# A change to a kernel

A Trainium2 kernel in Tile. Each change is traced through the code before it is run; then its result is given, and at the end why.

## The inputs

From the reference program:

~~~python
D_MODEL = 1024
BATCH = 1
SEQ = 512
DEPTH = 1
HEAD_DIM = 64
RMS_EPS = 1e-6
NEG_INF = -1e30
ATTN_SCALE = HEAD_DIM ** -0.5
POOL_WIDTH = 512
POOL_GROUPS = 4
POOL_GROUP_DIM = POOL_WIDTH // POOL_GROUPS
POOL_WINDOWS = (2, 4, 8, 16)
SWA_Q_HEADS = 8
SWA_KV_HEADS = 2
SWA_GROUP = SWA_Q_HEADS // SWA_KV_HEADS
SWA_WINDOW = 128
SWA_BLOCK = 128
SWA_WIDTH = SWA_Q_HEADS * HEAD_DIM
SWA_KV_WIDTH = SWA_KV_HEADS * HEAD_DIM
MOBA_HEADS = 8
MOBA_BLOCK = 256
MOBA_TOPK = 3
MOBA_Q_CHUNK = 64
MOBA_WIDTH = MOBA_HEADS * HEAD_DIM
N_BRANCH = 3
IN_SIZES = (POOL_WIDTH, POOL_WIDTH,
            SWA_WIDTH, SWA_KV_WIDTH, SWA_KV_WIDTH, SWA_WIDTH,
            MOBA_WIDTH, MOBA_WIDTH, MOBA_WIDTH, MOBA_WIDTH,
            N_BRANCH * D_MODEL)
IN_WIDTH = sum(IN_SIZES)
kernel_name = "hybrid_pool_swa_moba_gated_merge"
_drawn_inputs = setup_inputs
def setup_inputs(seed: int = 0) -> dict:
    key = jax.random.key(seed)
    ks = jax.random.split(key, 11)
    nrm = jax.random.normal
    x = nrm(ks[0], (BATCH, SEQ, D_MODEL), jnp.float32)
    norm_g = 1.0 + 0.05 * nrm(ks[1], (DEPTH, D_MODEL), jnp.float32)
    w_in = nrm(ks[2], (DEPTH, D_MODEL, IN_WIDTH), jnp.float32) * D_MODEL ** -0.5
    pool_w = nrm(ks[3], (DEPTH, POOL_GROUPS, POOL_GROUP_DIM, POOL_GROUP_DIM), jnp.float32) * POOL_GROUP_DIM ** -0.5
    pool_scale = 1.0 + 0.1 * nrm(ks[4], (DEPTH, POOL_WIDTH), jnp.float32)
    sink_logits = 0.5 * nrm(ks[5], (DEPTH, SWA_Q_HEADS), jnp.float32)
    w_proj_a = nrm(ks[6], (DEPTH, POOL_WIDTH, D_MODEL), jnp.float32) * POOL_WIDTH ** -0.5
    w_proj_b = nrm(ks[7], (DEPTH, SWA_WIDTH, D_MODEL), jnp.float32) * SWA_WIDTH ** -0.5
    w_proj_c = nrm(ks[8], (DEPTH, MOBA_WIDTH, D_MODEL), jnp.float32) * MOBA_WIDTH ** -0.5
    w_out = nrm(ks[9], (DEPTH, D_MODEL, D_MODEL), jnp.float32) * D_MODEL ** -0.5
    final_norm_g = 1.0 + 0.05 * nrm(ks[10], (D_MODEL,), jnp.float32)
    return {"x": x, "norm_g": norm_g, "w_in": w_in, "pool_w": pool_w, "pool_scale": pool_scale,
            "sink_logits": sink_logits, "w_proj_a": w_proj_a, "w_proj_b": w_proj_b,
            "w_proj_c": w_proj_c, "w_out": w_out, "final_norm_g": final_norm_g}
def setup_inputs(seed=0):
    import zlib
    import numpy as np
    out = dict(_drawn_inputs(seed))
    spreads = {}
    factors = {'sink_logits': 26.121}
    for name, (base, spread) in spreads.items():
        noise = np.random.default_rng([zlib.crc32(name.encode()), seed]).standard_normal(out[name].shape)
        drawn = base * np.exp(spread * noise) if base else spread * noise
        out[name] = __import__('jax').numpy.asarray(drawn.astype(out[name].dtype))
    for name, factor in factors.items():
        out[name] = (out[name] * factor).astype(out[name].dtype)
    return out
~~~

## The kernel

This version passes the check below.

~~~python
from contextlib import ExitStack
import concourse.bass as bass
import concourse.tile as tile
from concourse import mybir
from concourse._compat import with_exitstack
from concourse.masks import make_identity
F32 = mybir.dt.float32
F32R = mybir.dt.float32r
I32 = mybir.dt.int32
AF = mybir.ActivationFunctionType
OP = mybir.AluOpType
P = 128
D = 1024
S = 512
KT = D // P
NT = S // P
HD = 64
NEG = -1e30
BIG = 3e38
EPS = 1e-6
SCALE = HD ** -0.5
WINDOWS = (2, 4, 8, 16)
WIDTHS = (("ax", 512), ("az", 512), ("bq", 512), ("bk", 128), ("bv", 128), ("bz", 512),
          ("cq", 512), ("ck", 512), ("cv", 512), ("cz", 512), ("ga", D), ("gb", D), ("gc", D))
UNITS = ([("cq", i) for i in range(4)] + [("ck", 0), ("ck", 1)] + [("cv", i) for i in range(4)]
         + [("ck", 2), ("ck", 3), ("bk", 0), ("bv", 0)] + [(n, i) for n in ("bq", "ax") for i in range(4)])
PAIRS = [(n, p) for n in ("az", "bz", "cz") for p in range(2)]
LEAD = 2
EARLY = 10
START, STEP = 57, 13
ON_SCALAR = (range(4,12))
SCORE, NORM = (0, 1, 6, 6), 10
TURN_C, TURN_B = (15, 17, 21), (18, 21)
WEIGH = (27, 29)
VTURN, MIX = 12, 22
TAIL = 3
ORDER = (0, 4, 1, 5, 2, 6, 3, 7)
AFTER = 283
SUMS = (118,128,138,148)
def weight_blocks():
    names = list(UNITS) + [(n, 2 * p + f) for n, p in PAIRS for f in range(2)]
    for kind in ("ga", "gb", "gc", "pab", "pc", "wo"):
        names += [(kind, j) for j in range(KT)]
    return [(name, 512 if name[0] == "pc" else 1024) for name in names]
def weight_items():
    def seven(n, p, between=()):
        a, s13, s24, d = (((n, x, p), c) for x, c in (("A", 1024), ("S13", 1024), ("S24", 1024), ("D", 512)))
        return [a, s13, *between, s24, d]
    items = [(u, 1024) for u in UNITS]
    for n, p in PAIRS:
        items += seven(n, p)
    order = [(n, p) for n in "abc" for p in range(4)]
    proj = [(("p" + n, p), 1024) for n, p in order]
    for m, (n, p) in enumerate(order):
        items += seven("g" + n, p, proj[m - LEAD:m - LEAD + 1] if m >= LEAD else ())
    return items + proj[len(proj) - LEAD:] + [(("wo", j), 1024) for j in range(KT)]
@with_exitstack
def trunk(ctx: ExitStack, tc: tile.TileContext, a, out: bass.AP):
    nc = tc.nc
    pool = ctx.enter_context(tc.tile_pool(name="sb", bufs=1))
    psum = ctx.enter_context(tc.tile_pool(name="ps", bufs=2, space=bass.MemoryType.PSUM))
    dram = ctx.enter_context(tc.tile_pool(name="dr", bufs=1, space=bass.MemoryType.DRAM))
    def const(name, shape, dt=F32):
        return pool.tile(shape, dt, name=name, tag=name, bufs=1)
    def t2(dt, name):
        return pool.tile([P, S], dt, name=name, tag="t2", bufs=4)
    def unit(dt, name, shape=(2, S)):
        return pool.tile([P, *shape], dt, name=name, tag="u", bufs=32)
    def halves(dt, name):
        u = unit(dt, name)
        return u[:, 0, :], u[:, 1, :]
    def bank(tag, name):
        return psum.tile([P, 512], F32, name=name, tag=tag, bufs=2)
    row = {name: n for n, (name, _) in enumerate(weight_blocks())}
    items = weight_items()
    index = {name: n for n, (name, _) in enumerate(items)}
    raw_w, w_hi, w_lo = {}, {}, {}
    done = {"load": 0, "split": 0}
    def raw_tile(n):
        raw_w[n] = pool.tile([P, 1024], F32, name=f"wr{n}", tag="wr", bufs=5)
        return raw_w[n]
    def load(m):
        (kind, *part, i), cols = items[m]
        if part == ["S24"]:
            return
        t = raw_tile(m)
        if kind in ("pa", "pb", "pc"):
            r = row["pc" if kind == "pc" else "pab", 2 * i]
            c = slice(512, 1024) if kind == "pb" else slice(0, 512)
            nc.sync.dma_start(t.rearrange("p (b c) -> p b c", b=2),
                              a["w"][r:r + 2, :, c].rearrange("b p c -> p b c"))
            return
        if not part:
            nc.sync.dma_start(t[:, :cols], a["w"][row[kind, i]][:, :cols])
            return
        f1 = row[kind, 2 * i]
        if part == ["A"]:
            nc.sync.dma_start(t, a["w"][f1])
        elif part == ["D"]:
            nc.sync.dma_start(t[:, :512], a["w"][f1 + 1][:, 512:])
        else:
            nc.sync.dma_start(t.rearrange("p (b c) -> p b c", b=2),
                              a["w"][f1:f1 + 2, :, :512].rearrange("b p c -> p b c"))
            nc.gpsimd.dma_start(t, a["w"][f1 + 1], accum_op=OP.add)
    def load_upto(n):
        while done["load"] <= min(n, len(items) - 1):
            load(done["load"])
            done["load"] += 1
    def parts_of(n):
        w_hi[n] = pool.tile([P, 1024], F32R, name=f"wh{n}", tag="wh", bufs=4)
        w_lo[n] = pool.tile([P, 1024], F32R, name=f"wl{n}", tag="wl", bufs=4)
    def split_cols(n, c):
        nc.scalar.copy(w_hi[n][:, c], raw_w[n][:, c])
        (nc.gpsimd if 4 <= n < 8 else nc.vector).tensor_sub(w_lo[n][:, c], raw_w[n][:, c], w_hi[n][:, c].bitcast(F32))
    def split_upto(n):
        while done["split"] <= min(n, len(items) - 1):
            m = done["split"]
            load_upto(m)
            if "S24" in items[m][0]:
                kind, _, p = items[m][0]
                a_, s13 = (index[kind, x, p] for x in ("A", "S13"))
                raw_w[m], s13 = raw_w[a_], raw_w[s13]
                one_, two_ = slice(0, 512), slice(512, 1024)
                nc.vector.tensor_add(raw_w[m][:, one_], raw_w[m][:, one_], s13[:, two_])
                nc.vector.tensor_add(raw_w[m][:, two_], raw_w[m][:, two_], raw_w[m][:, one_])
            parts_of(m)
            split_cols(m, slice(0, items[m][1]))
            done["split"] += 1
            load_upto(m + 4)
    def weights(name, ahead=3):
        n = index[name]
        split_upto(n + ahead)
        return w_hi[n], w_lo[n]
    def split(src, name):
        hi, lo = halves(F32R, name)
        nc.scalar.copy(hi, src)
        nc.vector.tensor_sub(lo, src, hi.bitcast(F32))
        return hi, lo
    def mm3(ps, lh, ll, rh, rl, start, stop, more=False):
        nc.tensor.matmul(ps, lh, rh, start=start, stop=False, skip_group_check=more)
        nc.tensor.matmul(ps, lh, rl, start=False, stop=False, skip_group_check=more)
        nc.tensor.matmul(ps, ll, rh, start=False, stop=stop, skip_group_check=more)
    opening = ctx.enter_context(ExitStack())
    opening.enter_context(tc.manual_schedule())
    one = const("one", [P, 1])
    nc.vector.memset(one, 1.0)
    nc.scalar.sqrt(one, one)
    zero = const("zero", [P, P])
    nc.vector.memset(zero, 0.0)
    warm = bank("T", "ps_warm")
    for n in range(2):
        nc.tensor.matmul(warm, zero, zero[:, 0:1].to_broadcast([P, 512]), start=True, stop=True)
    g_sb = const("g_sb", [P, KT])
    nc.scalar.dma_start(g_sb, a["norm_g"])
    xT = [h for k in range(0, KT, 2) for h in halves(F32, f"xT{k}")]
    for n in range(2):
        raw_tile(n)
    for k in range(KT):
        nc.sync.dma_start(xT[k], a["xT"][:, k, :])
        if k % 2 == 0:
            c = slice(k * P, (k + 2) * P)
            for n in range(2):
                nc.sync.dma_start(raw_w[n][:, c], a["w"][n][:, c])
    done["load"] = 2
    load_upto(3)
    xn = [unit(F32, f"xn{t}", (D,)) for t in range(NT)]
    for t in range(NT):
        nc.sync.dma_start(xn[t], a["x"][t * P:(t + 1) * P, :])
    sink_sb = const("sink_sb", [P, 8])
    nc.gpsimd.dma_start(sink_sb, bass.AP(tensor=a["sink"].tensor, offset=a["sink"].offset, ap=[[0, P], [1, 8]]))
    psc_sb = const("psc_sb", [P, 4])
    nc.gpsimd.dma_start(psc_sb, a["pool_scale"])
    ident = const("ident", [P, P])
    make_identity(nc, ident)
    mask_c = const("mask_c", [P, 512])
    nc.gpsimd.memset(mask_c, 0.0)
    nc.gpsimd.affine_select(out=mask_c[:, 384:], in_=mask_c[:, 384:], compare_op=OP.is_ge, fill=NEG,
                            base=0, pattern=[[-1, P]], channel_multiplier=1)
    mask_s = const("mask_s", [P, 256])
    nc.gpsimd.memset(mask_s, 0.0)
    nc.gpsimd.affine_select(out=mask_s[:, :P], in_=mask_s[:, :P], compare_op=OP.is_gt, fill=NEG,
                            base=0, pattern=[[1, P]], channel_multiplier=-1)
    nc.gpsimd.affine_select(out=mask_s[:, P:], in_=mask_s[:, P:], compare_op=OP.is_ge, fill=NEG,
                            base=0, pattern=[[-1, P]], channel_multiplier=1)
    count = const("count", [P, 16], I32)
    nc.gpsimd.iota(count, pattern=[[1, 16]], base=1, channel_multiplier=0)
    inv_count = const("inv_count", [P, 16])
    nsink = const("nsink", [P, 8])
    xg = []
    for n in range(2):
        parts_of(n)
    first = [bank("big", f"acc{n}") for n in range(2)]
    for k in range(KT):
        hi, lo = halves(F32R, f"xg{k}")
        nc.scalar.activation(hi, xT[k], AF.Copy, scale=g_sb[:, k:k + 1])
        nc.vector.scalar_tensor_tensor(lo, xT[k], g_sb[:, k:k + 1], hi.bitcast(F32),
                                       op0=OP.mult, op1=OP.subtract)
        xg.append((hi, lo))
        if k % 2 == 0:
            for n in range(2):
                split_cols(n, slice(k * P, (k + 2) * P))
        for n in range(2):
            c = slice(k * P, (k + 1) * P)
            mm3(first[n], w_hi[n][:, c], w_lo[n][:, c], hi, lo, k == 0, k == KT - 1)
    nc.vector.tensor_copy(inv_count, count)
    nc.vector.reciprocal(inv_count, inv_count)
    nc.vector.tensor_scalar_mul(nsink, sink_sb, -1.0)
    done["split"] = 2
    small = const("small", [P, 32])
    rstd = const("rstd", [P, NT])
    nscale = const("nscale", [P, NT])
    rstd_bc = const("rstd_bc", [P, S])
    hT, hpair = {}, {}
    def square(t):
        junk = pool.tile([P, 1280], F32, name=f"junk{t}", tag="p", bufs=2)
        nc.scalar.activation(junk[:, :D], xn[t], AF.Square, accum_out=small[:, t:t + 1])
    def norm_rows():
        nc.vector.tensor_scalar(small[:, 4:8], small[:, 0:4], 0.25 / D, 0.25 * EPS, op0=OP.mult, op1=OP.add)
        v, y, z = small[:, 4:8], small[:, 8:12], small[:, 12:16]
        nc.scalar.sqrt(y, v)
        nc.vector.reciprocal(z, y)
        nc.vector.tensor_mul(z, z, v)
        nc.vector.tensor_add(z, z, y)
        nc.vector.reciprocal(rstd, z)
        nc.vector.tensor_scalar_mul(nscale, rstd, -SCALE)
    def norm_bcast():
        ps = bank("T", "ps_bc")
        for t in range(NT):
            nc.tensor.transpose(ps[:, t * P:(t + 1) * P], rstd[:, t:t + 1].to_broadcast([P, P]), ident)
        nc.scalar.copy(rstd_bc, ps)
    def normed(k):
        tmp = t2(F32, f"ht{k}")
        nc.vector.scalar_tensor_tensor(tmp, xT[k], g_sb[:, k:k + 1], rstd_bc, op0=OP.mult, op1=OP.mult)
        i, x = k % 4, k // 4
        if x == 0:
            hpair[i] = unit(F32R, f"hh{i}"), unit(F32R, f"hl{i}")
        hi, lo = (u[:, x, :] for u in hpair[i])
        nc.scalar.copy(hi, tmp)
        hT[k] = hi, lo, tmp
    def normed_rest(k):
        hi, lo, tmp = hT[k]
        nc.vector.tensor_sub(lo, tmp, hi.bitcast(F32))
        hT[k] = hi, lo
    parts, full, both, away = {}, {}, {}, {}
    pw = []
    vt = {}
    def aside(kind, p):
        if (kind, p) not in away:
            away[kind, p] = dram.tile([P, 2, S], F32, name=f"dr{kind}{p}", tag=f"dr{kind}{p}")
        return away[kind, p]
    def back(kind):
        for p in range(2):
            both[kind, p] = unit(F32, f"{kind}{p}")
            nc.sync.dma_start(both[kind, p], away[kind, p])
    def evacuate(u, ps):
        kind, i = u
        if kind == "ck" and UNITS.index(u) < EARLY:
            scaled = t2(F32, f"{kind}{i}s")
            nc.vector.tensor_mul(scaled, ps, rstd_bc)
            ps = scaled
        if kind in ("cq", "ck", "bq", "bk"):
            hi, lo = split(ps, f"{kind}{i}")
            top, low = slice(0, HD), slice(HD, P)
            if kind[1] == "q":
                two = parts[u] = unit(F32R, f"{kind}{i}two")
                moves = ((two, top, 0, hi, top), (two, low, 0, lo, top),
                         (two, low, 1, hi, low), (two, top, 1, lo, low))
            else:
                his, los = parts[u] = unit(F32R, f"{kind}{i}his"), unit(F32R, f"{kind}{i}los")
                moves = [(two, to, side, src, of) for two, src in ((his, hi), (los, lo))
                         for to, side, of in ((top, 0, top), (low, 0, top), (low, 1, low), (top, 1, low))]
            for two, to, side, src, of in moves:
                nc.sync.dma_start(two[to, side, :].bitcast(F32), src[of, :].bitcast(F32))
        else:
            full[u] = t2(F32, f"{kind}{i}")
            nc.scalar.copy(full[u], ps)
            if kind == "ax":
                pool_windows(i)
    def keep_v(t, ps):
        p3 = ps.rearrange("p (h d) -> p h d", h=8)
        vt[t] = unit(F32R, f"v{t}", (8, 2, HD))
        hi, lo = vt[t][:, :, 0, :], vt[t][:, :, 1, :]
        nc.scalar.activation(hi, p3, AF.Copy, scale=rstd[:, t:t + 1])
        nc.vector.scalar_tensor_tensor(lo, p3, rstd[:, t:t + 1], hi.bitcast(F32), op0=OP.mult, op1=OP.subtract)
    def turn_v(u):
        src = full.pop(u)
        ps = bank("T", "ps_v8")
        for t in range(NT):
            nc.tensor.transpose(ps[:, t * P:(t + 1) * P], src[:, t * P:(t + 1) * P], ident)
        p4 = ps.rearrange("p (t h d) -> p t h d", t=NT, h=2)
        vt["b"] = unit(F32R, "vb", (NT, 2, 2, HD))
        for n in range(2):
            hi, lo = vt["b"][:, :, n, 0, :], vt["b"][:, :, n, 1, :]
            nc.scalar.copy(hi, p4[:, :, n, :])
            nc.vector.tensor_sub(lo, p4[:, :, n, :], hi.bitcast(F32))
    def pool_windows(i):
        w = WINDOWS[i]
        x = full.pop(("ax", i))
        cur, n = x, 1
        while n < w:
            nxt = t2(F32, f"xs{i}_{n}")
            nc.gpsimd.tensor_copy(nxt[:, :n], cur[:, :n])
            nc.vector.tensor_add(nxt[:, n:], cur[:, n:], cur[:, :S - n])
            cur, n = nxt, 2 * n
        pooled = t2(F32, f"pooled{i}")
        nc.vector.scalar_tensor_tensor(pooled, cur, 1.0 / w, x, op0=OP.mult, op1=OP.subtract)
        e = w - 1
        nc.vector.tensor_mul(pooled[:, :e], cur[:, :e], inv_count[:, :e])
        nc.vector.tensor_sub(pooled[:, :e], pooled[:, :e], x[:, :e])
        parts["pooled", i] = split(pooled, f"po{i}")
    def pool_weights():
        pw_raw = t2(F32, "pw_raw")
        nc.gpsimd.dma_start(pw_raw, a["pool_w"])
        pw.extend(split(pw_raw, "pw"))
    def pool_mix(i):
        ps = bank("PV", f"ps_mix{i}")
        c = slice(i * P, (i + 1) * P)
        mm3(ps, pw[0][:, c], pw[1][:, c], *parts["pooled", i], True, True)
        o = t2(F32, f"oa{i}")
        nc.scalar.activation(o, ps, AF.Copy, scale=psc_sb[:, i:i + 1])
        nc.sync.dma_start(aside("oa", i // 2)[:, i % 2, :], o)
    heads, exps = {}, []
    class Head:
        pass
    def head(s):
        if s not in heads:
            h = heads[s] = Head()
            h.moba = s < 8
            n = s if h.moba else s - 8
            h.block, h.par = divmod(n, 2)
            h.rows = slice(h.par * HD, (h.par + 1) * HD)
            h.sink = h.block + 4 * h.par
            h.v = (lambda j: vt[j][:, n, :, :]) if h.moba else (lambda j: vt["b"][:, j, h.par, :, :])
            h.q = parts["cq" if h.moba else "bq", h.block]
            h.k = parts[("ck", h.block) if h.moba else ("bk", 0)]
            h.p = pool.tile([P, 1280], F32, name=f"p{s}", tag="p", bufs=2)
            h.st = pool.tile([P, 16], F32, name=f"st{s}", tag="st", bufs=4)
            h.pt, h.o = {}, None
        return heads[s]
    def place(h, i):
        if h.moba:
            return 64 * i * (i + 1), (i + 1) * P, 0
        return 256 * i, P if i == 0 else 256, max(0, i - 1) * P
    def score(s, i):
        h = head(s)
        at, n, k0 = place(h, i)
        wide = max(n, 192)
        ps = bank("S", f"ps_s{s}_{i}")
        qc, kc = slice(i * P, (i + 1) * P), slice(k0, k0 + wide)
        nc.tensor.matmul(ps[:, :wide], h.q[:, h.par, qc], h.k[0][:, h.par, kc], start=True, stop=False)
        nc.tensor.matmul(ps[:, :wide], h.q[:, h.par, qc], h.k[1][:, h.par, kc], start=False, stop=True)
        dst = h.p[:, at:at + n]
        if h.moba:
            mask, scale, least = mask_c[:, 512 - n:], nscale[:, i:i + 1], BIG
        else:
            mask, scale, least = mask_s[:, 256 - n:], -SCALE, nsink[:, h.sink:h.sink + 1]
        nc.vector.tensor_tensor_reduce(out=dst, in0=ps[:, :n], in1=mask, scale=scale, scalar=least,
                                       op0=OP.add, op1=OP.min, accum_out=h.st[:, i:i + 1])
        exps.append(nc.scalar.activation(dst, dst, AF.Exp, bias=h.st[:, i:i + 1], scale=-1.0,
                                         accum_out=h.st[:, 4 + i:5 + i]))
        if i == NT - 1 and not h.moba:
            exps[-1] = nc.scalar.activation(h.st[:, 8:12], h.st[:, 0:4], AF.Exp, bias=sink_sb[:, h.sink:h.sink + 1])
    def normalise(s):
        h = head(s)
        if not h.moba:
            nc.vector.tensor_add(h.st[:, 4:8], h.st[:, 4:8], h.st[:, 8:12])
        nc.vector.reciprocal(h.st[:, 12:16], h.st[:, 4:8])
        for i in range(NT):
            at, n, _ = place(h, i)
            dst = h.p[:, at:at + n]
            if s in ON_SCALAR:
                nc.scalar.activation(dst, dst, AF.Copy, scale=h.st[:, 12 + i:13 + i])
            else:
                nc.vector.tensor_scalar_mul(dst, dst, h.st[:, 12 + i:13 + i])
    def turn(s, b):
        h = head(s)
        if h.moba:
            cells = ([(0, i) for i in range(4)], [(1, i) for i in range(1, 4)],
                     [(2, 2), (2, 3), None, (3, 3)])[b]
        else:
            cells = ([(0, 0), (0, 1), (2, 2), (2, 3)], [(1, 1), (1, 2), None, (3, 3)])[b]
        ps = bank("T", f"ps_t{s}_{b}")
        x, gap = 0, None
        for cell in cells:
            if cell is None:
                gap = x
                x += 64
                continue
            j, i = cell
            at, n, k0 = place(h, i)
            off = at + j * P - k0
            nc.tensor.transpose(ps[:, x:x + P], h.p[:, off:off + P], ident)
            x += P
        hi, lo = halves(F32R, f"pt{s}_{b}")
        if gap is None:
            spans = [slice(0, x)]
        else:
            spans = [slice(0, gap), slice(gap + 64, x)]
            for t in (hi, lo):
                nc.gpsimd.memset(t[:, gap:gap + 64].bitcast(F32), 0.0)
        for c in spans:
            nc.scalar.copy(hi[:, c], ps[:, c])
            nc.vector.tensor_sub(lo[:, c], ps[:, c], hi[:, c].bitcast(F32))
        h.pt[b] = hi, lo
    def weigh(s, half):
        h = head(s)
        if h.moba:
            steps = [(0, 0, 0, 512, 0), (1, 1, 0, 384, 128), (2, 2, 0, 256, 256), (2, 3, 256, 192, 320)]
        else:
            steps = [(0, 0, 0, 256, 0), (0, 2, 256, 256, 256), (1, 1, 0, 256, 128), (1, 3, 256, 192, 320)]
        if h.o is None:
            h.o = bank("PV", f"ps_o{s}")
        for n in (0, 1) if half == 0 else (2, 3):
            b, j, x, w, q0 = steps[n]
            v = h.v(j)
            for e in range(2):
                nc.tensor.matmul(h.o[:, q0:q0 + w], v, h.pt[b][e][:, x:x + w],
                                 start=n == 0 and e == 0, stop=n == 3 and e == 1)
        if half == 1:
            kind = "oc" if h.moba else "ob"
            both_parts = t2(F32, f"op{s}")
            nc.scalar.copy(both_parts, h.o)
            o = aside(kind, h.block // 2)[h.rows, h.block % 2, :]
            nc.sync.dma_start(o, both_parts[:HD, :])
            nc.gpsimd.dma_start(o, both_parts[HD:, :], accum_op=OP.add)
    sums = {}
    def sums_ready(i):
        r = unit(F32, f"r{i}")
        s4 = unit(F32, f"s4{i}", (4, 256))
        nc.vector.tensor_add(r, *(u.bitcast(F32) for u in hpair[i]))
        b11, b21 = r[:, 0, :256], r[:, 1, :256]
        nc.vector.tensor_sub(s4[:, 0:2, :], r[:, 0, :].rearrange("p (a c) -> p a c", a=2), r[:, :, 256:])
        nc.vector.tensor_sub(s4[:, 2, :], s4[:, 1, :], b11)
        nc.vector.tensor_add(s4[:, 3, :], s4[:, 2, :], b21)
        hi, lo = unit(F32R, f"Th{i}", (4, 256)), unit(F32R, f"Tl{i}", (4, 256))
        nc.scalar.copy(hi, s4)
        nc.vector.tensor_sub(lo, s4, hi.bitcast(F32))
        sums[i] = hi, lo
    def rows_part(k0, c):
        return [(hT[k][0][:, c], hT[k][1][:, c]) for k in range(k0, k0 + 4)]
    def seven(n, p, dst, tags, between=None, function=None):
        sn = unit(F32, f"sn{n}{p}", (4, 256))
        left, right = slice(0, 256), slice(256, 512)
        pa, pb, pd = (bank(tag, f"ps_{x}{n}{p}") for tag, x in zip(tags, "abd"))
        def product(ps, part, half, h, start):
            wh, wl = weights((n, part, p))
            for i in range(4):
                c = slice(half * 512 + i * P, half * 512 + (i + 1) * P)
                mm3(ps[:, left], wh[:, c], wl[:, c], *h[i], start and i == 0, i == 3, not start)
                if i % 2 == 1:
                    tick()
            return ps[:, left]
        def total(q):
            return [(sums[i][0][:, q, :], sums[i][1][:, q, :]) for i in range(4)]
        nc.scalar.copy(sn[:, 0, :], product(pa, "A", 0, rows_part(0, left), True))
        nc.scalar.copy(sn[:, 3, :], product(pd, "S13", 0, total(1), True))
        c11 = product(pb, "A", 1, rows_part(4, left), True)
        nc.vector.tensor_add(dst[:, 0, left], c11, sn[:, 0, :])
        if between:
            between(0)
        nc.scalar.copy(sn[:, 1, :], product(pa, "S24", 0, total(2), False))
        if function:
            function(dst[:, 0, left], dst[:, 0, left])
        c21 = product(pd, "D", 0, total(3), False)
        nc.vector.tensor_sub(dst[:, 1, left], c21, sn[:, 1, :])
        nc.scalar.copy(sn[:, 2, :], product(pa, "S13", 1, total(0), False))
        nc.vector.tensor_sub(dst[:, 1, right], sn[:, 3, :], sn[:, 2, :])
        if between:
            between(1)
        c12 = product(pa, "S24", 1, rows_part(4, right), False)
        if function:
            function(dst[:, 1, :], dst[:, 1, :])
            function(dst[:, 0, right], c12, (n, p) == ("gc", 3))
        else:
            nc.scalar.copy(dst[:, 0, right], c12)
    todo = {}
    def at(chunk, f, *args):
        todo.setdefault(chunk, []).append((f, args))
    chunk_of = {u: KT * n for n, u in enumerate(UNITS)}
    for n, c in ((2, 15), (3, 16), (4, 22), (5, 28), (6, 34), (7, 40), (8, 49), (9, 57), (10, 65), (11, 73)):
        at(c, split_upto, n)
    for n, c in ((0, 17), (1, 18)):
        at(c, evacuate, UNITS[n], first[n])
    for t, c in enumerate((19, 21, 23, 25)):
        at(c, square, t)
    at(27, norm_rows)
    at(32, norm_bcast)
    for n, k in enumerate(ORDER):
        at(32 + 3 + 5 * n, normed, k)
        at(32 + 5 + 5 * n, normed_rest, k)
    at(chunk_of["ax", 0], pool_weights)
    for u in UNITS:
        if u[0] == "bv":
            at(chunk_of[u] + VTURN, turn_v, u)
        if u[0] == "ax":
            at(chunk_of[u] + MIX, pool_mix, u[1])
    for s in range(16):
        c = START + STEP * s
        for i, d in enumerate(SCORE):
            at(c + d, score, s, i)
        at(c + NORM, normalise, s)
        for b, d in enumerate(TURN_C if s < 8 else TURN_B):
            at(c + d, turn, s, b)
        for half, d in enumerate(WEIGH):
            at(c + d, weigh, s, half)
    for i2, c in enumerate(SUMS):
        at(c, sums_ready, i2)
    chunk = 15
    def tick():
        nonlocal chunk
        for f, args in todo.pop(chunk, ()):
            f(*args)
        chunk += 1
    tick()
    for n, u in enumerate(UNITS[2:], 2):
        if n == 6:
            opening.close()
        src = xg if n < EARLY else hT
        wh, wl = weights(u, 0 if n < EARLY else 2)
        if u[0] == "cv":
            if u[1] == 0:
                vb = [bank(("big", "PV")[t // 2], f"acc_v{t}") for t in range(NT)]
            for m in range(8):
                k, t = 2 * u[1] + m // 4, m % 4
                tc_, c = slice(t * P, (t + 1) * P), slice(m // 4 * 512, (m // 4 + 1) * 512)
                mm3(vb[t], src[k][0][:, tc_], src[k][1][:, tc_], wh[:, c], wl[:, c], k == 0, k == KT - 1)
                if k == KT - 1:
                    keep_v(t, vb[t])
                tick()
            continue
        ps = bank("big" if n >= 6 else "PV" if n < 4 else "S", f"acc_{u[0]}{u[1]}")
        for m in range(KT):
            k = m if n < EARLY else ORDER[m]
            c = slice(k * P, (k + 1) * P)
            mm3(ps, wh[:, c], wl[:, c], src[k][0], src[k][1], m == 0, m == KT - 1)
            if m == KT - 1:
                evacuate(u, ps)
            tick()
    for n, p in PAIRS:
        z = unit(F32, f"{n}{p}")
        seven(n, p, z, ("big", "PV", "big"))
        nc.sync.dma_start(aside(n, p), z)
    y, merged, ms = {}, {}, {}
    def gated(n):
        with tc.issue_after(exps[-1].ins):
            for p in range(2):
                z = both[n + "z", p]
                nc.scalar.activation(z, z, AF.Silu)
        for i in range(4):
            o, z = (both[kind, i // 2][:, i % 2, :] for kind in ("o" + n, n + "z"))
            nc.vector.tensor_mul(o, o, z)
            y[n, i] = split(o, f"y{n}{i}")
    def sigmoid(out_, in_, last=False):
        ins = nc.scalar.activation(out_, in_, AF.Sigmoid)
        if last:
            with tc.issue_after(ins.ins):
                nc.scalar.sqrt(one, one)
    def project(n, p, sig, f):
        wh, wl = weights(("p" + n, p))
        if n == "a" and f == 0:
            ms[p] = unit(F32, f"m{p}")
        j, m = 2 * p + f, ms[p][:, f, :]
        ps = bank("T", f"ps_p{n}{j}")
        for i in range(4):
            c = slice(f * 512 + i * P, f * 512 + (i + 1) * P)
            mm3(ps, wh[:, c], wl[:, c], *y[n, i], i == 0, i == 3)
            tick()
        if n == "a":
            nc.vector.tensor_mul(m, ps, sig[:, f, :])
        else:
            t = t2(F32, f"t{n}{j}")
            nc.vector.tensor_mul(t, ps, sig[:, f, :])
            nc.vector.tensor_add(m, m, t)
        if n == "c":
            merged[j] = split(m, f"mg{j}")
    def sigmoids():
        with tc.issue_after(exps[-1].ins):
            for sig in early:
                sigmoid(sig, sig)
    early = []
    at(AFTER - 10, back, "az")
    at(AFTER - 10, back, "oa")
    at(AFTER, gated, "a")
    at(AFTER, sigmoids)
    waiting = []
    def between(f):
        if len(waiting) > LEAD:
            project(*waiting[0], f)
            if f == 1:
                n, p, _ = waiting.pop(0)
                if p == 0 and n != "c":
                    back("ob" if n == "a" else "oc")
                    back("bz" if n == "a" else "cz")
                if p == 1 and n != "c":
                    gated("b" if n == "a" else "c")
    for m, (n, p) in enumerate((n, p) for n in "abc" for p in range(4)):
        sig = unit(F32, f"sig{n}{p}")
        if m < LEAD - 1:
            early.append(sig)
        waiting.append((n, p, sig))
        seven("g" + n, p, sig, ("big", "PV", "big" if m < LEAD else "S"), between, None if m < LEAD - 1 else sigmoid)
    while waiting:
        n, p, sig = waiting.pop(0)
        for f in range(2):
            project(n, p, sig, f)
    assert not todo, sorted(todo)
    acc = [unit(F32, f"acc{t}", (D,)) for t in range(NT)]
    for t in range(NT):
        nc.gpsimd.dma_start(acc[t], a["x"][t * P:(t + 1) * P, :])
    fg_sb = halves(F32, "fg")
    for n in range(2):
        nc.gpsimd.dma_start(fg_sb[n], bass.AP(tensor=a["fg"].tensor, offset=a["fg"].offset + n * 512,
                                              ap=[[0, P], [1, 512]]))
    last = list(range(KT - TAIL, KT))
    accs, wo = {}, {}
    prod = {}
    def tail_mm(t, hf, js, lo=0, hi=512):
        tc_, c = slice(t * P, (t + 1) * P), slice(hf * 512 + lo, hf * 512 + hi)
        new = (t, hf, lo) not in accs
        if new:
            accs[t, hf, lo] = bank({0: "S", 1: "PV", 2: "T", 3: "big"}[t] if lo == 0 else "S", f"ps_z{t}{hf}{lo}")
        for n, j in enumerate(js):
            mm3(accs[t, hf, lo][:, :hi - lo], merged[j][0][:, tc_], merged[j][1][:, tc_],
                wo[j][0][:, c], wo[j][1][:, c], new and n == 0, j == (last[0] - 1 if (t, hf) == (3, 1) and j < last[0] else KT - 1))
    for j in range(KT - TAIL):
        wo[j] = weights(("wo", j))
        for t in range(NT):
            for hf in range(2):
                tail_mm(t, hf, [j])
    c31 = slice(512, 1024)
    nc.vector.tensor_add(acc[3][:, c31], acc[3][:, c31], accs.pop((3, 1, 0)))
    for j in last:
        wo[j] = weights(("wo", j))
    ss = const("ss", [P, 48])
    def col(t, n):
        return ss[:, 12 * t + n:12 * t + n + 1]
    def tail_sum(t, hf, part, lo=0, hi=512):
        c = slice(hf * 512 + lo, hf * 512 + hi)
        add = nc.vector.tensor_add(acc[t][:, c], acc[t][:, c], accs[t, hf, lo][:, :hi - lo])
        junk = pool.tile([P, 1280], F32, name=f"sq{t}{part}", tag="p", bufs=2)
        nc.scalar.activation(junk[:, lo:hi], acc[t][:, c], AF.Square, accum_out=col(t, part))
        v = nc.vector.tensor_scalar(col(t, 3 + part), col(t, part), 0.25 / D, 0.25 * EPS if part == 0 else
                                    col(t, 2 + part), op0=OP.mult, op1=OP.add)
        return add, v
    def tail_mul(t, hf, eng, lo=0, hi=512):
        if not prod.get((t, 0)):
            prod[t, 0], prod[t, 1] = halves(F32, f"yo{t}")
        eng.tensor_mul(prod[t, hf][:, lo:hi], acc[t][:, hf * 512 + lo:hf * 512 + hi], fg_sb[hf][:, lo:hi])
    def tail_factor(t, part):
        v, y, z, r = col(t, 3 + part), col(t, 6), col(t, 7), col(t, 8)
        nc.scalar.sqrt(y, v)
        nc.vector.reciprocal(z, y)
        nc.vector.scalar_tensor_tensor(z, z, v, y, op0=OP.mult, op1=OP.add)
        nc.vector.reciprocal(r, z)
    def tail_store(t):
        rows = slice(t * P, (t + 1) * P)
        nc.vector.tensor_scalar_mul(prod[t, 1], prod[t, 1], col(t, 8))
        nc.scalar.activation(prod[t, 0], prod[t, 0], AF.Copy, scale=col(t, 8))
        for hf in (1, 0):
            nc.sync.dma_start(out[rows, hf * 512:(hf + 1) * 512], prod[t, hf])
    for t, hf in ((0, 0), (0, 1), (1, 0), (1, 1)):
        tail_mm(t, hf, last[:-1])
    for t, hf in ((0, 0), (0, 1), (1, 0), (1, 1)):
        tail_mm(t, hf, last[-1:])
        tail_sum(t, hf, hf)
        tail_mul(t, hf, nc.vector if t == 1 else nc.gpsimd)
    tail_mm(2, 0, last)
    tail_sum(2, 0, 0)
    tail_mul(2, 0, nc.gpsimd)
    tail_factor(0, 1)
    tail_factor(1, 1)
    tail_store(0)
    tail_mm(2, 1, last)
    tail_sum(2, 1, 1)
    tail_mul(2, 1, nc.gpsimd)
    tail_store(1)
    tail_factor(2, 1)
    tail_mm(3, 0, last)
    tail_sum(3, 0, 0)
    tail_mm(3, 1, last, 0, 256)
    tail_sum(3, 1, 1, 0, 256)
    tail_mm(3, 1, last, 256, 512)
    add, v = tail_sum(3, 1, 2, 256, 512)
    tail_store(2)
    tail_mul(3, 0, nc.gpsimd)
    with tc.issue_after(add.ins):
        tail_mul(3, 1, nc.vector, 0, 256)
    with tc.issue_after(v.ins):
        tail_mul(3, 1, nc.vector, 256, 512)
    tail_factor(3, 2)
    tail_store(3)
def _layout(x, norm_g, w_in, pool_w, pool_scale, sink_logits, w_proj_a, w_proj_b, w_proj_c, w_out,
            final_norm_g):
    import numpy as np
    f = lambda v: np.asarray(v)
    x, w_in, w_out = f(x)[0], f(w_in)[0], f(w_out)[0]
    cols, o = {}, 0
    for n, width in WIDTHS:
        cols[n] = w_in[:, o:o + width]
        o += width
    def pairs(v, axis):
        s = list(v.shape)
        s[axis:axis + 1] = [2, 4, HD]
        return np.swapaxes(v.reshape(s), axis, axis + 1).reshape(v.shape)
    cols["bq"], cols["bz"] = pairs(cols["bq"], 1), pairs(cols["bz"], 1)
    proj = {"a": f(w_proj_a)[0], "b": pairs(f(w_proj_b)[0], 0), "c": f(w_proj_c)[0]}
    def block(w, j):
        k = w.shape[0] // P
        return w[:, j * P:(j + 1) * P].reshape(k, P, P).transpose(1, 0, 2).reshape(P, k * P)
    blocks = weight_blocks()
    w = np.zeros((len(blocks), P, 1024), x.dtype)
    for n, ((kind, j), width) in enumerate(blocks):
        if kind == "pab":
            w[n, :, :512], w[n, :, 512:] = block(proj["a"], j), block(proj["b"], j)
        elif kind == "pc":
            w[n, :, :512] = block(proj["c"], j)
        elif kind == "wo":
            w[n] = w_out[j * P:(j + 1) * P, :]
        elif kind == "cv":
            w[n] = cols[kind][2 * j * P:2 * (j + 1) * P].reshape(2, P, 512).transpose(1, 0, 2).reshape(P, 1024)
        else:
            w[n] = block(cols[kind], j)
    return {
        "x": x,
        "xT": x.T.reshape(KT, P, S).transpose(1, 0, 2),
        "norm_g": f(norm_g)[0].reshape(KT, P).T,
        "w": w,
        "pool_w": f(pool_w)[0].transpose(1, 0, 2).reshape(P, 512),
        "pool_scale": f(pool_scale)[0].reshape(4, P).T,
        "sink": f(sink_logits)[0],
        "fg": f(final_norm_g),
    }
def kernel(**inputs):
    import numpy as _np
    import concourse.bacc as _bacc
    import concourse.tile as _tile
    from concourse import mybir as _mybir
    from concourse.bass_utils import run_bass_kernel_spmd as _run
    nc = _bacc.Bacc("TRN2", target_bir_lowering=False, num_devices=1)
    arrays, args = {}, {}
    for name, v in _layout(**inputs).items():
        v = _np.ascontiguousarray(v)
        arrays[f"in_{name}"] = v
        args[name] = nc.dram_tensor(f"in_{name}", v.shape, _mybir.dt.from_np(v.dtype), kind="ExternalInput").ap()
    out = nc.dram_tensor("out_0", (S, D), _mybir.dt.float32, kind="ExternalOutput").ap()
    with _tile.TileContext(nc) as tc:
        trunk(tc, args, out)
    r = _run(nc, [arrays], core_ids=[0])
    return r.results[0]["out_0"].reshape(1, S, D)
~~~

## The check

Each version is built for the chip and then run in the instruction-level simulator with its race detector on. The run must end, and the outputs must be finite and agree with the reference within bounds. A version can fail by a data race, a semaphore race, a deadlock, NaN or inf, wrong values, a read of memory that it has not written, or a refusal by the build. The simulator fills memory that was never written with NaN and refuses most reads of bytes that still belong to an earlier tile. Tile gives a tile its slot at its first write; tiles of one tag take their slots in the order in which the code first writes them, while other ready work may be reordered; a deadlock over slots is found when the kernel is built. The race detector takes semaphore waits and drains, with what follows from them, as order. Queue order serves between TensorE's matmuls and transposes, except in the row-tile case below; on another engine it does not order a compute instruction's write after an earlier compute instruction's read, whatever the distance. It also counts as data races, when nothing orders them, two engines on one PSUM bank and 32-partition quadrant, reads included; two matmuls from different row tiles of one tiling mode into one bank and quadrant; and two Pool instructions in which different Q7 cores both read or both write the same 16 partitions, the cores being counted from each operand's start partition. A wait on an engine's compute instruction covers its earlier compute instructions. Most reads of SBUF or PSUM bytes last written under another tensor's name are refused, padding included.

## Change 1, to the kernel above

~~~diff
--- before.py
+++ after.py
@@ -65,7 +65,7 @@
     def t2(dt, name):
         return pool.tile([P, S], dt, name=name, tag="t2", bufs=4)
     def unit(dt, name, shape=(2, S)):
-        return pool.tile([P, *shape], dt, name=name, tag="u", bufs=32)
+        return pool.tile([P, *shape], dt, name=name, tag="u", bufs=29)
     def halves(dt, name):
         u = unit(dt, name)
         return u[:, 0, :], u[:, 1, :]
@@ -77,12 +77,10 @@
     raw_w, w_hi, w_lo = {}, {}, {}
     done = {"load": 0, "split": 0}
     def raw_tile(n):
-        raw_w[n] = pool.tile([P, 1024], F32, name=f"wr{n}", tag="wr", bufs=5)
+        raw_w[n] = pool.tile([P, 1024], F32, name=f"wr{n}", tag="wr", bufs=8)
         return raw_w[n]
     def load(m):
         (kind, *part, i), cols = items[m]
-        if part == ["S24"]:
-            return
         t = raw_tile(m)
         if kind in ("pa", "pb", "pc"):
             r = row["pc" if kind == "pc" else "pab", 2 * i]
@@ -96,6 +94,12 @@
         f1 = row[kind, 2 * i]
         if part == ["A"]:
             nc.sync.dma_start(t, a["w"][f1])
+        elif part == ["S24"]:
+            nc.sync.dma_start(t, a["w"][f1])
+            nc.gpsimd.dma_start(t[:, 512:], a["w"][f1][:, :512], accum_op=OP.add)
+            s1 = raw_w[index[kind, "S13", i]][:, 512:]
+            for half in range(2):
+                nc.gpsimd.dma_start(t[:, half * 512:(half + 1) * 512], s1, accum_op=OP.add)
         elif part == ["D"]:
             nc.sync.dma_start(t[:, :512], a["w"][f1 + 1][:, 512:])
         else:
@@ -116,17 +120,10 @@
         while done["split"] <= min(n, len(items) - 1):
             m = done["split"]
             load_upto(m)
-            if "S24" in items[m][0]:
-                kind, _, p = items[m][0]
-                a_, s13 = (index[kind, x, p] for x in ("A", "S13"))
-                raw_w[m], s13 = raw_w[a_], raw_w[s13]
-                one_, two_ = slice(0, 512), slice(512, 1024)
-                nc.vector.tensor_add(raw_w[m][:, one_], raw_w[m][:, one_], s13[:, two_])
-                nc.vector.tensor_add(raw_w[m][:, two_], raw_w[m][:, two_], raw_w[m][:, one_])
             parts_of(m)
             split_cols(m, slice(0, items[m][1]))
             done["split"] += 1
-            load_upto(m + 4)
+            load_upto(m + 8)
     def weights(name, ahead=3):
         n = index[name]
         split_upto(n + ahead)
~~~

### Trace

1. The diff, in order.
 - `unit`: tag `u` goes from 32 to 29 slots of 4096 B.
 - `raw_tile`: tag `wr` goes from 5 to 8 slots of 4096 B.
 - `load`: "S24" items no longer return early. They take a `wr` tile and get one sync DMA and three accumulating Pool DMAs, one from DRAM and two from the "S13" tile.
 - `split_upto`: the two VectorE adds that rewrote the "A" tile go, and the look-ahead becomes `load_upto(m + 8)`.

2. Space. `u` gives back 3 * 4096 = 12288 B per partition and `wr` takes 3 * 4096 = 12288 B. The total is unchanged, so space raises no refusal.

3. Is S24 still the same value? Let f1 = [A1, A2] and f1+1 = [B1, B2].
 - S13 is [A1+B1, B1+B2].
 - The old adds gave one = A1+B1+B2 and two = A2+A1+B1+B2.
 - The new DMAs give [A1, A2], then [A1, A1+A2], then B1+B2 added to each half, which is the same pair.
 - `raw_w[index[kind, "S13", i]]` exists by then, because `seven` lists S13 before S24.
 - The values hold up to rounding.

4. Are the accumulates legal and ordered?
 - The Trainium skill's DMA page ties accumulation to the GpSimd queue, and all three are on `nc.gpsimd`. It also says that accumulates to the same bytes need the earlier one's semaphore.
 - Both the destination and `s1` are pool tiles, so Tile sees write after write on `t` and read after write on S13, and it generates the waits.
 - The removed adds took their waits on the "A" tile with them. No later line writes that tile, so nothing needs those waits.

5. Does `wr` wedge at look-ahead 8?
 - After m = 2 is split, loads run to item 10. Items 8, 9 and 10 need the slots of items 0, 1 and 2, all split by then.
 - In the middle, S13 at s and S24 at s+1 or s+2 are both loaded before item s+8 asks for S13's slot.
 - At the end, `min(n, len(items) - 1)` stops the loop. This part closes.

6. Tag `u` is the reduced one. Does its population fit in 29? Early trips, with tiles still needed counted in code order:
 - The opening holds xT 4, xn 4 and xg 8 = 16.
 - At chunk 95: hh/hl 8, v 4, cq1-3 3, ck1 and ck2 4, new ck3 with its temporary 3, and head 1's pt 3 = 25.
 - At chunk 135: hh/hl 8, v 4, cq3 1, ck3 2, bk 2, vb 1, bq0-1 2, Th/Tl 4, pt 3, and bq2 with its temporary 2 = 29, an exact fit.

7. From chunk 143 the code order passes 29: at 143, 27 lasting tiles + 2 pt + 1 temporary = 30. Does that block for ever?
 - `weigh(5, 0)` reads only pt tiles already written, so it may run ahead and free both.
 - At 148 head 7's scores may run ahead and free cq3 and ck3.
 - From 150 a single pt or pooled tile cycles at a time. The n = 0 matmuls of `weigh` need only `pt[0]`, and `pool_mix` frees a pooled tile once its matmuls reach a PV bank.
 - The 32-slot version also exceeds its count here: 28 lasting + pw + pt 3 + r and s4 = 34. Reordering of independent work closes this stretch.

8. The gate phase, with lasting tiles `hpair` 8 and `sums` 8 = 16. `rows_part` and `total` read them through gc3, so none goes early.
 - After `project("a", 0)`, `back("ob")` and `back("bz")` bring in 4 tiles.
 - Live: 16 + sig a1, a2 (2) + y a (4) + ms0 (1) + both (4) = 27.

9. m = 3 (ga3): `sn` makes 28, sig a3 29, and `between(0)` wants ms1, the thirtieth. Can something free itself?
 - The rest of that `seven` writes no new `u` tile. Its banks are "big", "PV" and "S", while the projection uses "T".
 - Its weights pass through the other `wh` and `wl` slots, beside the one held by the projection.
 - It can therefore run ahead and release `sn`. Then ms1 is written, `project("a", 1)` ends, and sig a1 goes.

10. Next `gated("b")` runs, before any later `u` tile. Live at that point: 16 + sig a2, a3 (2) + ms0, ms1 (2) + y a0-a3 (4) + ob0, ob1, bz0, bz1 (4) = 28.
 - `y[n, i] = split(o, ...)` for i = 0 takes slot 29. For i = 1 it needs a thirtieth.
 - Does i = 0 release anything? `both[kind, i // 2]` puts i = 0 and i = 1 in the same ob0 and bz0. ob0 is still to be read by the i = 1 split, which is the blocked one. Even if bz0's reads finish early, its status must be settled.

11. bz0, corrected: its last read is `tensor_mul(o, o, z)` for i = 1, which writes ob0 in place and takes no `u` slot. That multiply can run ahead, as can those for i = 2 and 3. So bz0 and bz1 can both be released before the splits finish, leaving 26 + the y tiles.
 - Then y b0 = 27 and y b1 = 28. ob0 goes, giving 27; y b2 = 28, y b3 = 29 and ob1 goes, giving 28. This point fits.

12. After `gated("b")`: 16 + sig 2 + ms 2 + y a 4 + y b 4 = 28. m = 4 (gb0) in code order: `sn` first makes 29, then sig b0 (first write at c11) wants a thirtieth, before `between(0)` reaches ms2.
 - `sn` is read by later lines of that `seven`: `dst[:, 0, left]` is formed from `c11` and `sn[:, 0, :]`, and the dst rows from `sn` 1, 2 and 3 also write sig b0. So `sn` cannot go before sig b0 is written.
 - sig a2 and a3 go only after `tensor_mul(m, ps, sig)` into ms2 and ms3, first written after sig b0 in code order.
 - y a goes only after `project("a", 2)` and `project("a", 3)`, four T tiles over 2 T banks. Their evacuation writes ms2, behind sig b0.
 - y b is read by later projections into T, behind those. ms0 and ms1 are read by b and c. The 16 lasting tiles are read by this and later gates.
 - All 29 holders wait on a tile behind sig b0, or on sig b0 itself. With 32 slots the same point needs 30, then 31 with ms2, and goes on.

13. Forecast: the S24 DMAs, the values and `wr` hold up. The three lost `u` slots leave gb0's gate tile without a slot while every holder waits behind it, whatever the reordering. The build should report a slot deadlock before any run.

Verdict before the run: it deadlocks (chance of passing: 4 in 100).

### Result

The version deadlocked.

~~~text
DeadlockException: Deadlock detected!
Tile sigb0_3665 (needed by I-3721, InstTensorTensor from kernel.py::455) is waiting for a slot of tag 'u' of pool 'sb' (bufs=29); all of that tag's slots are held by Th0_1131, Th1_1256, Th2_1362, Th3_1465, Tl0_1132, Tl1_1257, Tl2_1363, Tl3_1466, hh0_396, hh1_458, hh2_524, hh3_598, hl0_397, hl1_459, hl2_525, hl3_599, m0_3381, m1_3551, siga2_3315, siga3_3485, sngb0_3666, ya0_3270, ya1_3274, ya2_3278, ya3_3282, yb0_3636, yb1_3640, yb2_3644, yb3_3648.
Tile ps_pa6_3894 (needed by I-3895, InstMatmult from kernel.py::137) is waiting for a slot of tag 'T' of pool 'ps' (bufs=2); all of that tag's slots are held by ps_pa4_3732, ps_pa5_3799.
Tile wh74_3884 (needed by I-3886, InstTensorCopy from kernel.py::117) is waiting for a slot of tag 'wh' of pool 'sb' (bufs=4); all of that tag's slots are held by wh70_3746, wh71_3766, wh72_3832, wh73_3852.
Tile wr82_3888 (needed by I-3889, InstDMACopy from kernel.py::98) is waiting for a slot of tag 'wr' of pool 'sb' (bufs=8); all of that tag's slots are held by wr74_3590, wr75_3674, wr76_3694, wr77_3726, wr78_3750, wr79_3770, wr80_3836, wr81_3856.
If the tiles on a line above must be live at the same time, raise bufs= for their tag or give some of them another tag.
  line 743, in kernel: with _tile.TileContext(nc) as tc:
~~~

## Trying a fix

Step 12 found it: the message's `sigb0` waits on 29 tag `u` holders, namely `hh`/`hl` 8, `Th`/`Tl` 8, `ya` 4, `yb` 4, `m0`, `m1`, `siga2`, `siga3` and `sngb0`. The T, `wh` and `wr` lines queue behind it. A repair must supply gb0's 31 slots.

~~~diff
--- before.py
+++ after.py
@@ -66,5 +66,5 @@
         return pool.tile([P, S], dt, name=name, tag="t2", bufs=4)
     def unit(dt, name, shape=(2, S)):
-        return pool.tile([P, *shape], dt, name=name, tag="u", bufs=29)
+        return pool.tile([P, *shape], dt, name=name, tag="u", bufs=31)
     def halves(dt, name):
         u = unit(dt, name)
@@ -78,5 +78,5 @@
     done = {"load": 0, "split": 0}
     def raw_tile(n):
-        raw_w[n] = pool.tile([P, 1024], F32, name=f"wr{n}", tag="wr", bufs=8)
+        raw_w[n] = pool.tile([P, 1024], F32, name=f"wr{n}", tag="wr", bufs=6)
         return raw_w[n]
     def load(m):
@@ -124,5 +124,5 @@
             split_cols(m, slice(0, items[m][1]))
             done["split"] += 1
-            load_upto(m + 8)
+            load_upto(m + 6)
     def weights(name, ahead=3):
         n = index[name]
~~~

gb0 needs 28 + `sn` + `sigb0` + `ms2` = 31. At gb1 `ms3` would be a 32nd, but the rest of that `seven` can release `sn`. At gb3 and gc0 the projection writes no new `u` tile and can free its gate. Space stays at 37 slots together, and load m + 6 reuses m's slot. The risks are those run-aheads and the S24 DMAs, never yet simulated. Chance of passing: 83 in 100.

The patched version passed the check.

The run confirms the diagnosis and that the two tags' 37 slots fit; it was in the simulator, not on a chip. The patch cures the fault but gives up `wr` at 8 and look-ahead 8, for 6 and 6. "A repair must supply gb0's 31 slots" is false: with 30, `sigb0` gets its slot and the rest of that `seven` can release `sngb0` for `ms[2]`. So 30 and 7 is another split to try. No run tested `load_upto(m + 6)` alone.

## Why change 1 failed

The rule comes from the code and the message. A tag `u` tile needs a free slot at its first write, and tiles of one tag are first written in code order. A full tag is harmless only if some holder's last access can run without the waiting tile; at gb0 none can. Before the change, `bufs=32` gave sigb0 its slot with room left for `ms[2]`.

On a chip. The build stops while the instructions are being ordered, so no program exists and nothing reaches a chip.

The trace in hindsight. Step 12 decided it and holds: it names both the waiter and the holders. Step 7 miscounts chunk 143. The lasting tiles are 28 once `bq3`'s own tile is counted (`hh`/`hl` 8, `v` 4, cq3 1, ck3 2, bk 2, vb 1, bq0-3 4, `Th`/`Tl` 6), so 2 pt and 1 temporary make 31, not 30.

The message also settles three doubts. m1 is held, so `ms[1]` got its slot as step 9 argued. yb0 to yb3 are held and no ob or bz tile is, so step 11's early release worked. The stretch in step 7 did not block, though it needs 31 in code order at chunk 143.

Steps 3 and 4, on the values and order of the new DMAs, were not run in the failing version, since it was never built; the patched version keeps those DMA lines and passed. On step 5, the build gave `wr` tiles their slots as far as wr81 before it stopped; the patched version passed with `wr` at 6 and look-ahead 6, so 8 and 8 was never run to the end.

To carry over. When slots of a shared tag are cut to pay for another tag, count the live tiles in first-write order through the late phases as well, and at each overflow ask whether any holder's last access can run without the waiting tile. A count above the limit is harmless only where such an access can.
